# A change to a kernel

A Trainium2 kernel in raw Bass. Each change is traced through the code before it is run; then its result is given, and at the end why.

## The inputs

From the reference program:

~~~python
D_MODEL = 1024
BATCH = 1
SEQ = 512
DEPTH = 1
CTX_LEN = 256
GRID_W = 64
EPS = 1e-6
N_ATTN_HEADS = 8
ATTN_DH = 64
ATTN_DV = 2 * ATTN_DH
ATTN_QK_DIM = N_ATTN_HEADS * 2 * ATTN_DH
ATTN_V_DIM = N_ATTN_HEADS * ATTN_DV
ATTN_SCALE = ATTN_DH ** -0.5
ATTN_QBLOCK = 128
ROPE_THETA = 10000.0
ROPE_AXIS_DIM = ATTN_DH // 2
D_SSD = D_MODEL
SSD_HEADDIM = 64
SSD_HEADS = D_SSD // SSD_HEADDIM
SSD_GROUPS = 4
SSD_HPG = SSD_HEADS // SSD_GROUPS
SSD_STATE = 128
SSD_CONV_W = 3
SSD_CHUNK = 64
XBC_DIM = D_SSD + 2 * SSD_GROUPS * SSD_STATE
IN_SPLITS = (ATTN_QK_DIM, 2 * ATTN_QK_DIM, 2 * ATTN_QK_DIM + ATTN_V_DIM, 2 * ATTN_QK_DIM + ATTN_V_DIM + D_SSD, 2 * ATTN_QK_DIM + ATTN_V_DIM + D_SSD + XBC_DIM, 2 * ATTN_QK_DIM + ATTN_V_DIM + D_SSD + XBC_DIM + 2 * SSD_HEADS)
IN_COLS = IN_SPLITS[-1] + 2 * D_MODEL
N_EXPERTS = 64
EXPERT_FF = 256
SHARED_FF = 256
TOP_K = 8
N_EXPERT_GROUPS = 8
TOPK_GROUPS = 4
ROUTED_SCALE = 2.5
MOE_BLOCK = 128
DEPTH_2 = 2
N_MIXERS = 2
def setup_inputs(seed=0):
    out = dict(first_inputs(seed))
    for name, value in second_inputs(seed + 1).items():
        if name != "x":
            out[name + "_2"] = value
    return out
def setup_inputs(seed=0):
    import zlib
    import numpy as np
    out = dict(_drawn_inputs(seed))
    spreads = {}
    factors = {'lam_k2': 2.834,
     'd_skip': 2.707,
     'attn_norm_2': 2.748,
     'ffn_norm_2': 2.686,
     'a_q_norm_2': 8.0,
     'a_k_norm_2': 8.0,
     'b_gate_bias_f_2': 4.282,
     'b_gate_bias_b_2': 3.745,
     'b_out_norm_2': 6.084}
    for name, (base, spread) in spreads.items():
        noise = np.random.default_rng([zlib.crc32(name.encode()), seed]).standard_normal(out[name].shape)
        drawn = base * np.exp(spread * noise) if base else spread * noise
        out[name] = jnp.asarray(drawn.astype(out[name].dtype))
    for name, factor in factors.items():
        out[name] = (out[name] * factor).astype(out[name].dtype)
    return out
~~~

## The kernel

This version passes the check below. Parts that the changes do not touch are left out, as marked.

~~~python
from collections import Counter
from contextlib import ExitStack
import concourse.bass as bass
from concourse import mybir
from concourse.alu_op_type import AluOpType as ALU
ACT = mybir.ActivationFunctionType
AX = mybir.AxisListType
F32 = mybir.dt.float32
F32R = mybir.dt.float32r
BF16 = mybir.dt.bfloat16
I32 = mybir.dt.int32
U32 = mybir.dt.uint32
P = 128
D = 1024
KT = D // P
T = 512
TC = 256
TA = T + TC
TT = T // P
AT = TA // P
# ... lines 21 to 23 left out
E_N, E_F = 64, 256
# ... lines 25 to 40 left out
CH_DIL = CH_SH + 3
CH_DILO = CH_DIL + 36
# ... lines 43 to 51 left out
SPLIT = [c for first, n in RUNS.items() for c in range(first, first + n)]
LO_APART = (CH_FF0, CH_FF1)
VEC = {}
def _cols():
    at = 0
    for name, n in [("cc", 16), ("b_ada", 48), ("g_pre_mix", 8), ("g_post_mix", 8), ("g_pre_ffn", 8),
# ... lines 58 to 60 left out
        VEC[name] = (at, n)
        at += n
    return at
NVEC = _cols()
CONSTS = ["ident", "ones", "pair", "triu", "tril", "triu_strict", "gtriu", "gtril"]
# ... lines 66 to 75 left out
    "sh_silu", "rt_experts", "rt_turned", "rt_hot", "rt_listed", "rt_rows",
    "dt_act_link", "context_rebuilt", "dve_link", "wdt_hi", "wdt_lo", "dt_rows", "dt_rows_out", "dt_exps", "xbc_rebuilt", "ssd_skip", "ssd_cxw", "ssd_cstatemm", "ssd_cstate",
    "st_sq", "st_acc", "st_sums", "st_ln", "st_rs", "st_normed", "st_full_v", "st_full_s", "ada_gain",
# ... lines 79 to 85 stand in the diff
    "gla_zeroed", "lg_ln", "lg_out", "lg_rstd", "lg_silu", "lg_sq", "lg_sums", "lin_abs", "lin_evac",
    "lin_exp", "lin_gate", "lin_ln", "lin_raw", "lin_z", "lin_zt",
    "ff0_gated", "ff0_prod", "ff1_gated", "ff1_prod", "fn_sq", "fn_acc", "fn_hi", "fn_lo", "fn_ss", "fn_ln", "fn_rs",
# ... lines 89 to 95 left out
def two_blocks(nc, wstream, x_t, ctx_t, vecs, consts, rope_t, gmask_t, dmask_t, iota_t, w_dt, w_router,
               we_gu, we_down, w_z, w_gate_fb, h2, ys, x_saved, out_t, dbg, stop):
    ctx = ExitStack()
    with ctx:
        def sb(name, shape, dt=F32):
            return ctx.enter_context(nc.sbuf_tensor(name, shape, dt))
        made = {}
        def sem(name):
            if name in MOE_SEMS:
                name = BLOCK1_SEMS[6 + MOE_SEMS.index(name)]
            if name in BLOCK2_SEMS:
                name = BLOCK1_SEMS[BLOCK2_SEMS.index(name)]
            if name not in made:
                made[name] = ctx.enter_context(nc.semaphore(name))
            return made[name]
# ... lines 111 to 130 left out
        ps = ctx.enter_context(nc.psum_tensor("ps", [P, 8, 512], F32))
        pf = ps[:, :, :].rearrange("p b n -> p (b n)")
        def bank(b, n=512, off=0):
            return pf[:, b * 512 + off:b * 512 + off + n]
        def view(at, *dims):
            n = 1
            for d in dims:
                n *= d
            ap = arena[:, at:at + n]
            if len(dims) == 2:
                return ap.rearrange("p (a b) -> p a b", b=dims[1])
            if len(dims) == 3:
                return ap.rearrange("p (a b c) -> p a b c", b=dims[1], c=dims[2])
            return ap
# ... lines 145 to 149 left out
        def split(ap, *dims):
            if len(dims) == 2:
                return ap.rearrange("p (a b) -> p a b", b=dims[1])
            return ap.rearrange("p (a b c) -> p a b c", b=dims[1], c=dims[2])
        def v(name, a=0, n=None):
            at, m = VEC[name]
            return vec[:, at + a:at + a + (m if n is None else n)]
        C = {name: cst[:, i, :] for i, name in enumerate(CONSTS)}
        XT = view(0, KT, T)
        HT = view(4096, KT, T)
        R = 8192
# ... lines 161 to 184 left out
        def whalf(c, part):
            first = run_of(c)
# ... lines 187 to 189 left out
        def chunk_hi(act, c):
            arrived(act, c)
            if c - 2 >= run_of(c):
                act.wait_ge(sem("chunk_done"), c - 1)
            act.activation(whalf(c, 0), ring[:, c % NSLOT, :], ACT.Copy).then_inc(sem("chunk_hi"), 1)
        def chunk_lo(pool, c):
            pool.wait_ge(sem("chunk_hi"), SPLIT.index(c) + 1)
# ... lines 197 to 200 left out
        def product(pe, out, c, at, rhs, start, stop, n=P):
# ... lines 202 to 211 left out
        class Halved:
# ... lines 213 to 217 left out
            def high(self, act, i):
                act.activation(self.hi[i], self.src[i], ACT.Copy).then_inc(sem(self.name + "_hi"), 1)
# ... lines 220 to 247 left out
        def ada_scalar(act):
            act.wait_ge(sem("loaded"), 32)
            act.activation(cs[:, :, :], split(v("cc"), KT, 2), ACT.Silu).then_inc(sem("ada_silu"), 1)
            load_exp_ln(act)
            act.wait_ge(sem("lam_dots"), 1)
            act.activation(small[:, 2:4], small[:, 0:2], ACT.Exp).then_inc(sem("lam_exp"), 1)
# ... lines 254 to 260 left out
            act.activation(ADA_OUT[:, 0:D], ADA_ROWS[:, 0:D], ACT.Copy).then_inc(sem("ada_rows"), 1)
            for x, n, m in TOKENS:
                act.wait_ge(sem("st_sums"), m + 1)
                act.activation(RSTD[m], bank(6 + m, n), ACT.Ln, scale=1.0 / D, bias=epst[:, :]).then_inc(sem("st_ln"), 1)
                act.wait_ge(sem("st_ln"), m + 1)
                act.activation(RSTD[m], RSTD[m], ACT.Exp, scale=-0.5).then_inc(sem("st_rs"), 1)
            act.wait_ge(sem("chunk_done"), CH_ADA + 8)
            act.activation(ADA_OUT[:, D:2 * D], ADA_ROWS[:, D:2 * D], ACT.Copy).then_inc(sem("ada_rows"), 1)
            chunk_hi(act, CH_QKV)
        def ada_tensor(pe):
            def turn(half):
                pe.wait_ge(sem("ada_rows"), half + 1)
                for m in range(8 * half, 8 * half + 8):
                    mm = pe.matmul(bank(5, 2, 2 * m), ADA_OUT[:, m * P:m * P + P], C["ident"][0:2, 0:2],
                                   start=True, stop=True)
                return mm
            pe.wait_ge(sem("ada_silu"), 1)
            for n in range(8):
# ... lines 279 to 286 left out
                if n == 6:
                    for x, w, m in TOKENS:
                        pe.wait_ge(sem("st_acc"), 7 * m + 7)
                        pe.matmul(bank(6 + m, w), C["ones"], SQ_TOTAL[m], start=True, stop=True).then_inc(sem("st_sums"), 1)
            turn(1).then_inc(sem("mod_columns"), 1)
# ... lines 292 to 295 left out
            dve.tensor_tensor(fold[:, :], C["ident"][:, 0:E_N], C["ident"][:, E_N:P], ALU.add)
# ... lines 297 to 325 left out
                              ALU.add).then_inc(sem("mod_used"), 1)
            dve.wait_ge(sem("mod_used"), 16 * MOD_GROUPS + 1)
# ... lines 328 to 422 left out
        def swap_halves(sp, dst, src, done):
            for to in range(0, P, 32):
                at = to + 32 if to % 64 == 0 else to - 32
# ... lines 426 to 549 left out
        SC = small[:, 8:40]
        def da_tensor(pe):
            def scores(n, c):
                h, qt = divmod(n, TT)
                if n >= 1:
                    pe.wait_ge(sem("da_exp"), 2 * (n - 1) + c + 1)
                q = Q[64 * c:64 * c + 64, h, qt * P:qt * P + P]
                pe.matmul(bank(2 * c), q, K[64 * c:64 * c + 64, h, 0:512], start=True, stop=True)
                pe.matmul(bank(2 * c + 1, 256), q, K[64 * c:64 * c + 64, h, 512:TA], start=True,
                          stop=True).then_inc(sem("da_scores"), 1)
            def turn(n):
                if n >= 1:
                    pe.wait_ge(sem("da_turned"), n)
                pe.wait_ge(sem("da_diff"), n + 1)
                for t in range(AT):
                    mm = pe.transpose(bank(4, P, t * P), prob(n, 0)[:, t * P:t * P + P], C["ident"])
                mm.then_inc(sem("da_turn"), 1)
            def values(h):
                pe.wait_ge(sem("da_turned"), 4 * h + 4)
                if h >= 1:
                    pe.wait_ge(sem("da_head"), h)
                for t in range(AT):
                    mm = pe.matmul(bank(6), V[:, t, h * P:h * P + P], wT(h)[:, t, :], start=(t == 0),
                                   stop=(t == AT - 1))
                mm.then_inc(sem("da_values"), 1)
# ... lines 575 to 603 left out
                dve.reciprocal(s[:, 6:8], s[:, 4:6]).then_inc(sem("da_recip"), 1)
                dve.wait_ge(sem("da_recip"), n + 1)
# ... lines 606 to 628 left out
        def da_scalar(act):
            def turned(n):
                h, qt = divmod(n, TT)
                act.wait_ge(sem("da_turn"), n + 1)
                if h >= 2 and qt == 0:
                    act.wait_ge(sem("da_values"), h - 1)
                if n == TT:
                    act.wait_ge(sem("context_rebuilt"), 1)
                act.activation(wT(h)[:, :, qt * P:qt * P + P], split(bank(4, TA), AT, P),
                               ACT.Copy).then_inc(sem("da_turned"), 1)
# ... lines 639 to 649 left out
            def exponent(n, c):
                s = SC[:, 16 * (n % 2):16 * (n % 2) + 16]
                act.wait_ge(sem("da_bias"), 2 * n + c + 1)
                if n >= 2:
                    act.wait_ge(sem("da_turn"), n - 1)
                act.activation(prob(n, c), pf[:, 1024 * c:1024 * c + TA], ACT.Exp, scale=0.125,
                               bias=s[:, 2 + c:3 + c], accum_out=s[:, 4 + c:5 + c]).then_inc(sem("da_exp"), 1)
# ... lines 657 to 718 left out
        def part(a, j, base, n, lo, hi):
            at = base + j * n
            return a[:, at + lo:at + hi]
        def xbc_scalar(act):
# ... lines 723 to 734 left out
            for ch in range(8):
# ... lines 736 to 738 left out
                for j in range(2):
                    m = 2 * ch + j
                    for first, n, base in SEGS:
                        ins = act.activation(XBC[:, m, first:first + n], part(acc(ch), j, base, n, 0, n), ACT.Identity,
                                             scale=v("conv_w", 16 + m, 1), bias=v("conv_b", m, 1))
# ... lines 744 to 863 left out
        def ssd_tensor(pe):
# ... lines 865 to 876 left out
            def rows(m, q):
# ... lines 878 to 887 left out
            def turn(i, t, with_b):
                tok = slice(t * P, t * P + P)
                for j in range(KT):
                    mm = pe.transpose(bank(0, P, j * P), XBC[:, j, tok], C["ident"])
                mm.then_inc(sem("ssd_xturn"), 1)
                if with_b:
                    for g in range(SSD_G):
                        mm = pe.transpose(bank(2, P, g * P), XBC[:, 8 + g, tok], C["ident"])
                    mm.then_inc(sem("ssd_bturn"), 1)
            def context_state(t, d):
# ... lines 898 to 903 left out
                for g in range(SSD_G):
                    mm = pe.matmul(bank(4 + 2 * d + g // 2, 256, (g % 2) * 256), CBTOK[t][:, g * P:g * P + P],
                                   CXW[d][:, g * 256:g * 256 + 256], start=(t == 0 and g % 2 == 0), stop=(t == 1),
                                   skip_group_check=True)
                mm.then_inc(sem("ssd_cstatemm"), 1)
            def output(m):
                d = STEPS[m][0]
                for h in range(SSD_H):
                    if h % 8 == 0:
                        pe.wait_ge(sem("ssd_decay"), 2 * m + h // 8 + 1)
                        pe.wait_ge(sem("ssd_ce"), 2 * m + h // 8 + 1)
                    o = bank(half_bank(m, 0), P, (h // 2) * P)[64 * (h % 2):64 * (h % 2) + 64, :]
                    pe.matmul(o, XDT[:, 64 * h:64 * h + 64], DM[:, h, :], start=True, stop=False)
                    mm = pe.matmul(o, STATE[d][:, 64 * h:64 * h + 64], EC[:, h, :], start=False, stop=True)
                mm.then_inc(sem("ssd_ymm"), 1)
# ... lines 919 to 1186 left out
                sp.wait_ge(sem("mod_used"), 16 * q)
# ... lines 1188 to 1198 left out
                        dve.tensor_scalar(MOD_SUM[i], w, x, None, ALU.mult).then_inc(sem("mod_used"), 1)
                    else:
                        dve.wait_ge(sem("mod_used"), 16 * q + 2 * k + i - 1)
                        dve.scalar_tensor_tensor(MOD_SUM[i], w, x, MOD_SUM[i], ALU.mult,
                                                 ALU.add).then_inc(sem("mod_used"), 1)
        def mod_group_tensor(pe, q):
            pe.wait_ge(sem("mod_used"), 16 * (q + 1))
# ... lines 1206 to 1323 left out
        BEI = view(K0 + 32, MAXBLK).bitcast(I32)
# ... lines 1325 to 1377 left out
        def rt_tensor(pe):
            for k in range(KT):
                rows = slice(E_N * (k % 2), E_N * (k % 2) + E_N)
# ... lines 1381 to 1410 left out
            pe.matmul(bank(5, MAXBLK)[0:1], BECOL, C["ident"][:, 0:MAXBLK], start=True, stop=True).then_inc(sem("rt_turned"), 1)
# ... lines 1412 to 1517 left out
        def moe_sync(sp):
# ... lines 1519 to 1528 left out
            first = [sp.value_load(BEI[0:1, s:s + 1], min_val=0, max_val=E_N - 1) for s in range(2)]
# ... lines 1530 to 1559 left out
        def moe_tensor(pe):
            def turn(s):
                for k in range(KT):
                    mm = pe.transpose(bank(2 * s, P, k * P), XB[s][:, k * P:k * P + P], C["ident"])
                mm.then_inc(sem(f"moe_turn{s}"), 1)
# ... lines 1565 to 1616 left out
            for s in range(2):
                pe.wait_ge(sem(f"moe_x{s}"), 16)
                turn(s)
                pe.transpose(bank(6 + s, P), C["ident"], C["ident"]).then_inc(sem(f"moe_x_free{s}"), 1)
# ... lines 1621 to 1624 left out
        def moe_scalar(act):
            def high(s, j, loaded):
                act.wait_ge(sem(f"moe_w{s}{j}"), loaded)
                act.activation(expert_hi(s, j), expert_raw(s, j), ACT.Copy).then_inc(sem("moe_gu_hi"), 1)
            def turned(s, n):
                act.wait_ge(sem(f"moe_turn{s}"), n)
                act.activation(XBT[s][0], pf[:, 1024 * s:1024 * s + 1024], ACT.Copy).then_inc(sem(f"moe_xt_hi{s}"), 1)
# ... lines 1632 to 1634 left out
            def pair_of_blocks(i, back):
# ... lines 1636 to 1641 left out
                act.activation(HIDT[0], bank(6, 256), ACT.Copy).then_inc(sem("moe_hidt0"), 1)
# ... lines 1643 to 1647 left out
                act.activation(YO[0], pf[:, 0:1024], ACT.Copy).then_inc(sem("moe_y0"), 1)
                act.activation(small[:, 60:61], epst[:, :], ACT.Copy).then_inc(sem("moe_y_full0"), 1)
# ... lines 1650 to 1661 left out
        def moe_vector(dve):
# ... lines 1663 to 1666 left out
            def turned(s, n):
                dve.wait_ge(sem(f"moe_xt_hi{s}"), n)
                dve.tensor_tensor(XBT[s][1], pf[:, 1024 * s:1024 * s + 1024], XBT[s][0].bitcast(F32),
                                  ALU.subtract).then_inc(sem(f"moe_xt{s}"), 1)
# ... lines 1671 to 1673 left out
            def pair_of_blocks(i, back):
# ... lines 1675 to 1688 left out
                dve.tensor_copy(YO[1], pf[:, 1024:2048]).then_inc(sem("moe_y1"), 1)
# ... lines 1690 to 1741 left out
        def gather_tensor(pe):
# ... lines 1743 to 1748 left out
            for t in range(TT):
                pe.wait_ge(sem("g_used"), 8 * t + 8)
                for j in range(KT):
                    mm = pe.matmul(bank(j, P, t * P), H2TOK[:, t, j * P:j * P + P], C["ident"], start=False,
                                   stop=(t == TT - 1), skip_group_check=True)
            chunk_done(mm)
        def gather_scalar(act):
            act.wait_ge(sem("chunk_done"), CH_SH + 3)
            for j in range(KT):
                act.activation(F[:, j, :], bank(j), ACT.Copy)
# ... lines 1759 to 1761 left out
        OD = view(R, KT, T)
        def dq(hq, g):
            return view(R + 4096 + 9216 * (hq % 2) + 3072 * g, 2, T)
        def dk(hq, g):
            return view(R + 5120 + 9216 * (hq % 2) + 3072 * g, 2, T)
        def dv(hq, g):
            return view(R + 6144 + 9216 * (hq % 2) + 3072 * g, TT, 256)
# ... lines 1769 to 1807 stand in the diff
                sp.wait_ge(sem("dil_qn"), n + 1)
                swap_halves(sp, DSW, DQN, "dil_swapped")
        def dil_tensor(pe):
            def project(h, aside=None):
                hq, g, s, j = dil_half(h)
                c = CH_DIL + h // 2
                before = dil_norm(h - 1) if h else None
                def between(eighth):
                    if eighth == 2 and aside is not None:
                        aside()
                    if eighth == 4 and before is not None:
# ... lines 1819 to 1821 left out
                if h >= 2:
                    pe.wait_ge(sem("dil_evac"), h - 1)
# ... lines 1824 to 1839 left out
                if j == 0:
                    mm.then_inc(sem("dil_half"), 1)
                else:
                    chunk_done(mm)
            def pair_sums(n, h):
                pe.wait_ge(sem("dil_sq_lo"), n + 1)
                if n >= 1:
# ... lines 1847 to 1899 stand in the diff
                before, n = dil_norm(h - 1) if h else None, dil_norm(h)
                if before is not None:
                    rstd(before)
                if j == 0:
                    act.wait_ge(sem("dil_half"), h // 2 + 1)
                else:
                    act.wait_ge(sem("chunk_done"), CH_DIL + h // 2 + 1)
                    if h // 2 + 2 < 36:
                        chunk_hi(act, CH_DIL + h // 2 + 2)
                if n is None:
                    act.activation(dv(hq, g)[:, 2 * j:2 * j + 2, :].rearrange("p a b -> p (a b)"), bank(5 + h % 2),
                                   ACT.Copy).then_inc(sem("dil_evac"), 1)
                else:
                    if n >= 2:
                        act.wait_ge(sem("dil_qn"), n - 1)
                    if n >= 1:
                        act.wait_ge(sem("dil_ss"), n)
                    act.activation(DSQ, bank(5 + h % 2), ACT.Square)
                    act.activation(DSQ_HI, bank(5 + h % 2), ACT.Square).then_inc(sem("dil_sq"), 1)
                    act.activation(DRAWS[n % 2], bank(5 + h % 2), ACT.Copy).then_inc(sem("dil_evac"), 1)
            def rstd(n):
                act.wait_ge(sem("dil_ss"), n + 1)
                if n >= 1:
                    act.wait_ge(sem("dil_qn"), n)
# ... lines 1924 to 1961 stand in the diff
            for h in range(4 * NH):
                n = dil_norm(h)
                if n is not None:
                    pool.wait_ge(sem("dil_qn"), n + 1)
                    if n >= 1:
                        pool.wait_ge(sem("dil_out"), n)
                    pool.tensor_tensor(DCO, DQN, rope[:, 0, :], ALU.mult).then_inc(sem("dil_cos"), 1)
                if h % 2 == 1 and h // 2 + 2 < 36:
                    chunk_lo(pool, CH_DIL + h // 2 + 2)
            pool.wait_ge(sem("chunk_done"), CH_DIL + 36)
# ... lines 1972 to 1978 stand in the diff
                n = dil_norm(h)
                dve.wait_ge(sem("dil_rstd"), n + 1)
                if n >= 1:
                    dve.wait_ge(sem("dil_cos"), n)
                dve.scalar_tensor_tensor(DQN, DRAWS[n % 2], v(("a_q_norm", "a_k_norm")[s], g, 1), DRS,
                                         ALU.mult, ALU.mult).then_inc(sem("dil_qn"), 1)
            def square_low(h):
                n = dil_norm(h)
                dve.wait_ge(sem("dil_sq"), n + 1)
                dve.tensor_tensor(DSQ_LO, DSQ, DSQ_HI.bitcast(F32), ALU.subtract).then_inc(sem("dil_sq_lo"), 1)
            def rotated(h):
                hq, g, s, j = dil_half(h)
                n = dil_norm(h)
                dve.wait_ge(sem("dil_swapped"), 64 * (n + 1))
                dve.tensor_tensor(DSW, DSW, rope[:, 1, :], ALU.mult).then_inc(sem("dil_sin"), 1)
# ... lines 1994 to 2015 stand in the diff
                if h >= 2 and dil_norm(h - 2) is not None:
                    rotated(h - 2)
                if dil_norm(h - 1) is not None:
# ... lines 2019 to 2043 stand in the diff
        RS = view(R + 32256, T)
        ZT, WG = rope[:, 0, :], rope[:, 1, :]
        RCOL = small[:, 40:44]
        class Scaled:
# ... lines 2048 to 2051 left out
            def high(self, act, k):
                self.ready(act, k)
                act.activation(self.halves[0][k], XT[:, k, :], ACT.Identity, scale=self.gain(k)).then_inc(sem("fn_hi"), 1)
            def square(self, act, k):
                if k >= 2:
                    act.wait_ge(sem("fn_acc"), 7 * self.m + max(1, k - 2))
                elif self.m:
# ... lines 2059 to 2075 left out
            def sums(self, pe, at):
                pe.wait_ge(sem("fn_acc"), 7 * self.m + 7)
                pe.matmul(at, C["ones"], SQ_SUM, start=True, stop=True).then_inc(sem("fn_ss"), 1)
            def rstd(self, act, at):
                act.wait_ge(sem("fn_ss"), self.m + 1)
                act.activation(RS, at, ACT.Ln, scale=1.0 / D, bias=epst[:, :]).then_inc(sem("fn_ln"), 1)
                act.wait_ge(sem("fn_ln"), self.m + 1)
                act.activation(RS, RS, ACT.Exp, scale=-0.5).then_inc(sem("fn_rs"), 1)
            def scale_ready(self, eng):
                eng.wait_ge(sem("fn_rs"), self.m + 1)
        def project_out(name, base, at, hi_at):
# ... lines 2087 to 2101 left out
            def source_high(act, k):
                act.activation(hi[k], src[:, k, :], ACT.Copy).then_inc(sem(name + "_hi"), 1)
# ... lines 2104 to 2130 left out
        def swiglu(f, base, scaled, banks_free):
# ... lines 2132 to 2176 left out
            def scalar(act, after=None, next_chunk=None):
                load_exp_ln(act)
                scaled.rstd(act, bank(7))
                for part, (first, tiles, t0) in enumerate(parts):
                    for n in range(tiles):
# ... lines 2182 to 2186 left out
                        act.activation(FHL[0][n], FU[n % 2], ACT.Copy).then_inc(S("hid_hi"), 1)
# ... lines 2188 to 2200 left out
            def vector(dve, after=None):
                sums = 0
                scaled.scale_ready(dve)
                for part, (first, tiles, t0) in enumerate(parts):
# ... lines 2205 to 2208 left out
                    for n in range(tiles):
                        dve.wait_ge(sem("chunk_done"), first + n + 1)
# ... lines 2211 to 2222 left out
                    for o, b in enumerate(down_ends(tiles)):
                        if b % 16 == 15:
                            dve.wait_ge(sem("chunk_done"), first + tiles + b // 16 + 1)
# ... lines 2226 to 2238 left out
        LH = HHL
# ... lines 2240 to 2249 left out
        def lin_tensor(pe):
# ... lines 2251 to 2260 left out
            for n in range(8):
# ... lines 2262 to 2274 left out
                else:
                    for t in range(TT):
                        for k in range(KT):
                            tokens = [half[k][:, t * P:t * P + P] for half in LH]
# ... lines 2279 to 2290 left out
        def lin_scalar(act):
# ... lines 2292 to 2298 left out
            for n in range(8):
# ... lines 2300 to 2310 left out
                if n >= 4:
                    for t in range(TT):
                        ins = act.activation(LV[:, t, (n - 4) * 256:(n - 3) * 256], acc2(n)[:, t * 256:t * 256 + 256], ACT.Copy,
                                             scale=RCOL[:, t:t + 1])
# ... lines 2315 to 2318 left out
        def lin_vector(dve):
            la = LA.rearrange("p a b c -> p (a b c)")
            def evacuate(n):
                dve.wait_ge(sem("chunk_done"), CH_GLA + n + 1)
                dst = (LQ, LK)[n // 2][:, 2 * (n % 2):2 * (n % 2) + 2, :]
                dve.tensor_tensor(dst, split(acc2(n), 2, T), RS.unsqueeze(1).to_broadcast([P, 2, T]),
                                  ALU.mult).then_inc(sem("lin_evac"), 1)
# ... lines 2326 to 2394 left out
        def gla_tensor(pe):
# ... lines 2396 to 2423 left out
            def states(h):
# ... lines 2425 to 2427 left out
                for x, (d, i) in enumerate(KVS):
                    c = ORDER[d][i]
                    rows = slice(64 * (c % 2), 64 * (c % 2) + 64)
# ... lines 2431 to 2436 left out
            def output(h):
                pe.wait_ge(sem("gla_summed"), h + 1)
                pe.wait_ge(sem("gla_state"), len(KVS) * (h + 1))
                for t in range(TT):
                    o = bank(4 + t // 2, 256, (t % 2) * 256)
                    pe.matmul(o, AMS[:, t, :], LV[:, t, h * 256:h * 256 + 256], start=(t % 2 == 0), stop=False,
                              skip_group_check=True)
                    steps = [(c, d) for c in (2 * t, 2 * t + 1) for d in range(2) if c != ORDER[d][0]]
                    for c, d in steps:
                        mm = pe.matmul(o[64 * (c % 2):64 * (c % 2) + 64, :], QTLS[h % 2][d][:, c * GC:c * GC + GC],
                                       SIN[d][:, c, :], start=False, stop=(t % 2 == 1 and (c, d) == steps[-1]),
                                       skip_group_check=True)
                mm.then_inc(sem("gla_omm"), 1)
# ... lines 2450 to 2462 left out
        def gla_vector(dve):
# ... lines 2464 to 2485 left out
            def masks(h):
# ... lines 2487 to 2493 left out
                for odd in range(2):
                    rows = slice(64 * odd, 64 * odd + 64)
# ... lines 2496 to 2514 left out
        def gla_scalar(act):
# ... lines 2516 to 2544 left out
            act.activation(OG[:, 2 * GH - 2:2 * GH, :], split(bank(6, 1024), 2, T), ACT.Copy).then_inc(sem("gla_o"), 1)
# ... lines 2546 to 2579 left out
        def lgate_scalar(act):
            def rstd(g):
                act.wait_ge(sem("lg_sums"), g + 1)
                act.activation(LR[g], bank(6 + g % 2), ACT.Ln, scale=1.0 / 256, bias=epst[:, :]).then_inc(sem("lg_ln"), 1)
                act.wait_ge(sem("lg_ln"), g + 1)
                act.activation(LR[g], LR[g], ACT.Exp, scale=-0.5).then_inc(sem("lg_rstd"), 1)
# ... lines 2586 to 2731 left out
def program(nc, a, out_t, dbg=None, stop=None):
# ... lines 2733 to 2735 left out
    two_blocks(nc, a["wstream"], a["x_t"], a["ctx_t"], a["vecs"], a["consts"], a["rope_t"], a["gmask_t"],
               a["dmask_t"], a["iota_t"], a["w_dt"], a["w_router"], a["we_gu"], a["we_down"], a["w_z"],
               a["w_gate_fb"], h2, ys, x_saved, out_t, dbg, stop)
def _tables(np):
# ... lines 2740 to 2744 left out
    consts = np.stack(mats, axis=1).astype(np.float32)
    def cs(ang):
        ang = np.concatenate([ang, ang, ang, ang], axis=-1)
        sign = np.where(np.arange(P) % 64 < 32, -1.0, 1.0)[:, None]
        return np.stack([np.cos(ang).T, sign * np.sin(ang).T], axis=1).astype(np.float32)
    t = np.arange(T, dtype=np.float32)
    inv1 = np.float32(10000.0) ** (-np.arange(0, 32, 2, dtype=np.float32) / np.float32(32))
    ang1 = np.concatenate([np.floor(t / 64)[:, None] * inv1, (t % 64)[:, None] * inv1], axis=-1)
# ... lines 2753 to 2755 left out
    s, q = i[:, None] % 64, np.arange(64)[None, :]
    gmask = np.stack([s <= q, s > q], axis=1).astype(np.uint32)
    big = np.float32(-1e30)
# ... lines 2759 to 2765 stand in the diff
    import numpy as np
    import concourse.bacc as bacc
    from concourse.bass_utils import run_bass_kernel_spmd as launch
# ... lines 2769 to 2775 left out
    def ffn(gu, down):
        gu, out, t0 = chunks(gate_up(gu)), [], 0
        for n in FF_PARTS:
            b = down[t0 * P:(t0 + n) * P].reshape(n, P, 2, 4, P)
            first, last = b[:, :, 0].transpose(0, 2, 1, 3), b[:, :, 1].transpose(2, 0, 1, 3)
            b = np.concatenate([first.reshape(-1, P, P), last.reshape(-1, P, P)]).reshape(-1, 16, P, P)
            out += [gu[t0:t0 + n], b.transpose(0, 2, 1, 3).reshape(-1, P, CHW)]
            t0 += n
        return np.concatenate(out)
# ... lines 2785 to 2788 left out
    merge = np.stack([w.reshape(D, 4, 256) for w in (wg[:, :D], wa, wg[:, D:], wsd)], axis=2).reshape(D, -1)
# ... lines 2790 to 2816 left out
    consts, rope1, rope2, gmask, dmask = _tables(np)
# ... lines 2818 to 2844 left out
~~~

## The check

Each version is built for the chip and then run in the instruction-level simulator with its race detector on. The run must end, and the outputs must be finite and agree with the reference within bounds. A version can fail by a data race, a semaphore race, a deadlock, NaN or inf, wrong values, a read of memory that it has not written, or a refusal by the build. The simulator fills memory that was never written with NaN and refuses most reads of bytes that still belong to an earlier tile.

## Change 1, to the kernel above

~~~diff
--- before.py
+++ after.py
@@ -79,7 +79,7 @@
 )
 BLOCK2_SEMS = (
     "dil_proj", "dil_proj_hi", "dil_proj_lo", "gla_proj", "gla_proj_hi", "gla_proj_lo",
-    "dil_bias", "dil_cos", "dil_evac", "dil_exp", "dil_half", "dil_ln", "dil_o", "dil_out", "dil_prob",
+    "dil_bias", "dil_cos", "dil_evac", "dil_first", "dil_exp", "dil_half", "dil_ln", "dil_o", "dil_out", "dil_prob",
     "dil_pv", "dil_qn", "dil_recip", "dil_rstd", "dil_scores", "dil_sin", "dil_ss", "dil_turn",
     "dil_turned", "gla_attn", "gla_b", "gla_diff", "gla_eb", "gla_ekend", "gla_enb", "gla_k", "gla_kend",
     "gla_kturn", "gla_kturned", "gla_kv", "gla_last", "gla_masked", "gla_o", "gla_omm", "gla_q", "gla_state", "gla_summed",
@@ -1769,39 +1769,56 @@
         DH = (rounded_rows(R + 22528, KT), rounded_rows(4096, KT))
         DRAW, DQN, DCO, DSQ, DRS = (view(R + 26624 + 512 * b, T) for b in range(5))
         DSW = view(R + 32256, T)
-        dmask = split(view(R + 29184, 1536).bitcast(BF16), 4, TA)
-        DPB = [view(R + 30720, TA), view(R + 4096, TA)]
-        DPT = [view(R + 31488, AT, P), view(R + 4096 + TA, AT, P)]
+        LAST = 24
+        DPAIRS = 32
+        DPB = {(0, 0): view(R + 30720, TA), (0, 1): view(R + 4096, TA), (1, 0): view(R + 8192, TA), (1, 1): view(R + 9728, TA)}
+        DPT = {(0, 0): view(R + 31488, AT, P), (0, 1): view(R + 4096 + TA, AT, P),
+               (1, 0): view(R + 8192 + TA, AT, P), (1, 1): view(R + 9728 + TA, AT, P)}
+        DPT_EARLY = view(R + 3072, AT, P)
+        dmask_flat = view(R + 29184, 1536).bitcast(BF16)
+        dmask_turned = view(R + 33408, TA // 2).bitcast(BF16)
         DRAWS = (DRAW, view(R + 32768, T))
         DSQ_HI, DSQ_LO, PAIR = rounded(R + 33792, T), rounded(R + 34304, T), rounded(R + 33280, P)
         WZ = wrt[:, :, :].rearrange("p a b -> p (a b)")[:, 0:KT * 48]
         def dil_load_gpsimd(pool):
             pool.dma_start(rope[:, :, :], rope_t[1]).then_inc(sem("dil_loaded"), 16)
-            pool.dma_start(dmask, dmask_t).then_inc(sem("dil_loaded"), 16)
+            pool.dma_start(dmask_flat, dmask_t[:, 0:4 * TA]).then_inc(sem("dil_loaded"), 16)
+            pool.dma_start(dmask_turned, dmask_t[:, 4 * TA:5 * TA]).then_inc(sem("dil_loaded"), 16)
             pool.dma_start(WZ, w_z).then_inc(sem("dil_loaded"), 16)
             pool.dma_start(x_saved, XT).then_inc(sem("dil_loaded"), 16)
-            pool.wait_ge(sem("dil_loaded"), 64)
+            pool.wait_ge(sem("dil_loaded"), 80)
         norm(XT, T, None, lambda k: v("attn_norm", k, 1), halves=DH, phases4=True)
         phases[-1]["gpsimd"] = dil_load_gpsimd
         def acc2(n):
             return pf[:, (n % 2) * 1024:(n % 2) * 1024 + 1024]
-        NH, NU_Q = 18, 16
+        NH = 18
         def dil_half(h):
             return h // NH, h % NH // 6, h % 6 // 2, h % 2
         def dil_norm(h):
             hq, g, s, j = dil_half(h)
             return None if s == 2 else 12 * hq + 4 * g + 2 * s + j
-        def dil_share(u):
-            x = u % NU_Q
-            return range(NH * (u // NU_Q + 1) + x * NH // NU_Q, NH * (u // NU_Q + 1) + (x + 1) * NH // NU_Q)
-        LAST = 3 * NU_Q
-        DU = 4 * NU_Q
-        def dil_unit(u):
-            return u // NU_Q, (u // 4) % 4, u % 4
-        def score_bank(u):
-            return 5 * score_pair(u)
-        def score_pair(u):
-            return 1 if u >= LAST and u % 2 else 0
+        def dil_share(p):
+            x = p % 8
+            return list(range(NH * (p // 8 + 1) + x * NH // 8, NH * (p // 8 + 1) + (x + 1) * NH // 8))
+        def dil_pair(p):
+            return p // 8, (p // 4) % 2, p % 4
+        def dil_set(p):
+            return p % 2 if p >= LAST else 0
+        def dil_probs(p, c):
+            return DPB[dil_set(p), c if p >= LAST else 0]
+        def dil_turned(p, c):
+            return DPT_EARLY if c == 1 and p < LAST else DPT[dil_set(p), c]
+        def dil_scores(p, c):
+            at = 2560 * dil_set(p) + TA * c
+            return pf[:, at:at + TA]
+        def dil_mask(p, c):
+            r = p % 4
+            if c == 0:
+                return dmask_flat[:, TA * r:TA * r + TA]
+            return dmask_turned if r == 0 else dmask_flat[:, TA * r - 256:TA * r + 512]
+        DTURN = pf[:, 1536:1536 + TA]
+        def dil_values(p):
+            return pf[:, 2304 + P * (p % 2):2304 + P * (p % 2) + P]
         def dil_swap(sp, h):
             n = dil_norm(h)
             if n is not None:
@@ -1847,53 +1864,68 @@
                     pe.wait_ge(sem("dil_ln"), n)
                 pe.matmul(bank(7), PAIR, DSQ_HI, start=True, stop=False)
                 pe.matmul(bank(7), PAIR, DSQ_LO, start=False, stop=True).then_inc(sem("dil_ss"), 1)
-            def scores(u):
-                hq, hl, r = dil_unit(u)
-                rows, j, b = slice(64 * (hl % 2), 64 * (hl % 2) + 64), hl // 2, score_bank(u)
-                if u % NU_Q == 0:
+            def scores(p):
+                hq, j, r = dil_pair(p)
+                if p % 8 == 0:
                     pe.wait_ge(sem("dil_out"), 12 * hq + 12)
                     pe.wait_ge(sem("dil_evac"), NH * hq + NH)
-                if u >= 1:
-                    pe.wait_ge(sem("dil_exp"), u if u <= LAST else u - 1)
-                pe.matmul(bank(b), dq(hq, 0)[rows, j, r * P:r * P + P], dk(hq, 0)[rows, j, :], start=True, stop=True)
-                for g in (1, 2):
-                    mm = pe.matmul(bank(b + 1, P, P * (g - 1)), dq(hq, g)[rows, j, r * P:r * P + P],
-                                   dk(hq, g)[rows, j, r * P:r * P + P], start=True, stop=True)
-                mm.then_inc(sem("dil_scores"), 1)
-            def turn(u):
-                pe.wait_ge(sem("dil_prob"), u + 1)
-                if u >= 1:
-                    pe.wait_ge(sem("dil_turned"), u)
+                if p >= 1:
+                    pe.wait_ge(sem("dil_exp"), 2 * p if p <= LAST else 2 * p - 2)
+                def one(c, g, at):
+                    rows, tokens = slice(64 * c, 64 * c + 64), slice(r * P, r * P + P)
+                    keys = dk(hq, g)[rows, j, :] if g == 0 else dk(hq, g)[rows, j, tokens]
+                    out = dil_scores(p, c)[:, at:at + (T if g == 0 else P)]
+                    return pe.matmul(out, dq(hq, g)[rows, j, tokens], keys, start=True, stop=True)
+                one(0, 1, 512)
+                one(0, 2, 640).then_inc(sem("dil_first"), 1)
+                one(1, 0, 256)
+                one(0, 0, 0).then_inc(sem("dil_scores"), 1)
+                pe.wait_ge(sem("dil_first"), p + 1)
+                one(1, 1, 0)
+                one(1, 2, P).then_inc(sem("dil_scores"), 1)
+            def turn(p, c):
+                n = 2 * p + c
+                pe.wait_ge(sem("dil_prob"), n + 1)
+                if n >= 1:
+                    pe.wait_ge(sem("dil_turned"), n)
                 for t in range(AT):
-                    mm = pe.transpose(bank(2, P, t * P), DPB[score_pair(u)][:, t * P:t * P + P], C["ident"])
+                    mm = pe.transpose(DTURN[:, t * P:t * P + P], dil_probs(p, c)[:, t * P:t * P + P], C["ident"])
                 mm.then_inc(sem("dil_turn"), 1)
-            def values(u):
-                hq, hl, r = dil_unit(u)
-                pe.wait_ge(sem("dil_turned"), u + 1)
-                if u % 8 == 0 and u:
-                    pe.wait_ge(sem("dil_o"), u // 8)
-                o = pf[64 * (hl % 2):64 * (hl % 2) + 64, 2048 + r * P:2048 + r * P + P]
-                for t in range(AT):
-                    val = (dv(hq, 0)[:, t, 64 * hl:64 * hl + 64] if t < TT
-                           else dv(hq, t - TT + 1)[:, r, 64 * hl:64 * hl + 64])
-                    mm = pe.matmul(o, val, DPT[score_pair(u)][:, t, :], start=(t == 0), stop=(t == AT - 1))
-                mm.then_inc(sem("dil_pv"), 1)
+            def values(p):
+                hq, j, r = dil_pair(p)
+                pe.wait_ge(sem("dil_turned"), 2 * p + 2)
+                if p >= 2:
+                    pe.wait_ge(sem("dil_o"), p - 1)
+                for x in range(AT):
+                    for c in range(2):
+                        hl = 2 * j + c
+                        t = x if c == 0 else (x + TT) % AT
+                        val = (dv(hq, 0)[:, t, 64 * hl:64 * hl + 64] if t < TT
+                               else dv(hq, t - TT + 1)[:, r, 64 * hl:64 * hl + 64])
+                        mm = pe.matmul(dil_values(p)[64 * c:64 * c + 64, :], val, dil_turned(p, c)[:, x, :],
+                                       start=(x == 0), stop=(x == AT - 1), skip_group_check=True)
+                        if x == AT - 1:
+                            mm.then_inc(sem("dil_pv"), 1)
             for h in range(NH):
                 project(h)
-            for u in range(LAST):
-                scores(u)
-                for i, h in enumerate(dil_share(u)):
-                    project(h, (lambda: values(u - 1)) if u and i == 0 else None)
-                turn(u)
+            for p in range(LAST):
+                share = dil_share(p)
+                scores(p)
+                project(share[0], (lambda: values(p - 1)) if p else None)
+                turn(p, 0)
+                for h in share[1:]:
+                    project(h)
+                turn(p, 1)
             values(LAST - 1)
             scores(LAST)
-            for u in range(LAST, DU):
-                if u + 1 < DU:
-                    scores(u + 1)
-                if u > LAST:
-                    values(u - 1)
-                turn(u)
-            values(DU - 1)
+            for p in range(LAST, DPAIRS):
+                if p + 1 < DPAIRS:
+                    scores(p + 1)
+                if p > LAST:
+                    values(p - 1)
+                for c in range(2):
+                    turn(p, c)
+            values(DPAIRS - 1)
         def dil_scalar(act):
             def evacuate(h):
                 hq, g, s, j = dil_half(h)
@@ -1924,38 +1956,48 @@
                 act.activation(DRS, bank(7), ACT.Ln, scale=1.0 / 64, bias=epst[:, :]).then_inc(sem("dil_ln"), 1)
                 act.wait_ge(sem("dil_ln"), n + 1)
                 act.activation(DRS, DRS, ACT.Exp, scale=-0.5).then_inc(sem("dil_rstd"), 1)
-            def turned(u):
-                act.wait_ge(sem("dil_turn"), u + 1)
-                if u >= 1:
-                    act.wait_ge(sem("dil_pv"), u if u <= LAST else u - 1)
-                act.activation(DPT[score_pair(u)].rearrange("p a b -> p (a b)"), bank(2, TA),
-                               ACT.Copy).then_inc(sem("dil_turned"), 1)
-            def exponent(u):
-                s = SC[:, 4 * (u % 2):4 * (u % 2) + 4]
-                act.wait_ge(sem("dil_bias"), u + 1)
-                if u >= 1:
-                    act.wait_ge(sem("dil_turn"), u if u <= LAST else u - 1)
-                act.activation(DPB[score_pair(u)], bank(score_bank(u), TA), ACT.Exp, scale=-1.0,
+            def turned(p, c):
+                act.wait_ge(sem("dil_turn"), 2 * p + c + 1)
+                if 1 <= p <= LAST:
+                    act.wait_ge(sem("dil_pv"), 2 * p)
+                elif p >= LAST + 2:
+                    act.wait_ge(sem("dil_pv"), 2 * p - 2)
+                act.activation(dil_turned(p, c).rearrange("p a b -> p (a b)"), DTURN, ACT.Copy).then_inc(sem("dil_turned"), 1)
+            def exponent(p, c):
+                n = 2 * p + c
+                s = SC[:, 4 * (n % 4):4 * (n % 4) + 4]
+                act.wait_ge(sem("dil_bias"), n + 1)
+                if 1 <= n <= 2 * LAST:
+                    act.wait_ge(sem("dil_turn"), n)
+                elif p >= LAST + 2:
+                    act.wait_ge(sem("dil_turn"), n - 3)
+                act.activation(dil_probs(p, c), dil_scores(p, c), ACT.Exp, scale=-1.0,
                                bias=s[:, 1:2], accum_out=s[:, 2:3]).then_inc(sem("dil_exp"), 1)
             chunk_hi(act, CH_DIL)
             chunk_hi(act, CH_DIL + 1)
             act.activation(PAIR, C["pair"], ACT.Copy)
             for h in range(NH):
                 evacuate(h)
-            for u in range(LAST):
-                if u:
-                    turned(u - 1)
-                exponent(u)
-                for h in dil_share(u):
+            for p in range(LAST):
+                share = dil_share(p)
+                if p:
+                    turned(p - 1, 1)
+                exponent(p, 0)
+                evacuate(share[0])
+                turned(p, 0)
+                exponent(p, 1)
+                for h in share[1:]:
                     evacuate(h)
-            turned(LAST - 1)
-            for u in range(LAST, DU):
-                exponent(u)
-                if u > LAST:
-                    turned(u - 1)
-                if u in (LAST + 1, LAST + 3):
-                    chunk_hi(act, CH_DILO + (u - LAST) // 2)
-            turned(DU - 1)
+            turned(LAST - 1, 1)
+            for p in range(LAST, DPAIRS):
+                for c in range(2):
+                    exponent(p, c)
+                    if p > LAST:
+                        turned(p - 1, c)
+                if p in (LAST + 4, LAST + 5):
+                    chunk_hi(act, CH_DILO + p - LAST - 4)
+            for c in range(2):
+                turned(DPAIRS - 1, c)
         def dil_gpsimd(pool):
             chunk_lo(pool, CH_DIL)
             chunk_lo(pool, CH_DIL + 1)
@@ -1972,7 +2014,7 @@
             pool.dma_start(XT, x_saved).then_inc(sem("dil_loaded"), 16)
             chunk_lo(pool, CH_DILO)
             chunk_lo(pool, CH_DILO + 1)
-            pool.wait_ge(sem("dil_loaded"), 80)
+            pool.wait_ge(sem("dil_loaded"), 96)
         def dil_vector(dve):
             def normed(h):
                 hq, g, s, j = dil_half(h)
@@ -1994,22 +2036,25 @@
                 dve.wait_ge(sem("dil_sin"), n + 1)
                 dve.wait_ge(sem("dil_cos"), n + 1)
                 dve.tensor_tensor((dq, dk)[s](hq, g)[:, j, :], DSW, DCO, ALU.add).then_inc(sem("dil_out"), 1)
-            def masked_max(u):
-                s = SC[:, 4 * (u % 2):4 * (u % 2) + 4]
-                a = bank(score_bank(u), TA)
-                dve.wait_ge(sem("dil_scores"), u + 1)
-                dve.tensor_tensor_reduce(a, a, dmask[:, u % 4, :], -0.125, 3e38, ALU.add, ALU.min,
+            def masked_max(p, c):
+                n = 2 * p + c
+                s = SC[:, 4 * (n % 4):4 * (n % 4) + 4]
+                a = dil_scores(p, c)
+                dve.wait_ge(sem("dil_scores"), 2 * p + 2)
+                dve.tensor_tensor_reduce(a, a, dil_mask(p, c), -0.125, 3e38, ALU.add, ALU.min,
                                          s[:, 1:2]).then_inc(sem("dil_bias"), 1)
-            def probs(u):
-                s = SC[:, 4 * (u % 2):4 * (u % 2) + 4]
-                dve.wait_ge(sem("dil_exp"), u + 1)
+            def probs(p, c):
+                n = 2 * p + c
+                s = SC[:, 4 * (n % 4):4 * (n % 4) + 4]
+                dve.wait_ge(sem("dil_exp"), n + 1)
                 dve.reciprocal(s[:, 3:4], s[:, 2:3]).then_inc(sem("dil_recip"), 1)
-                dve.wait_ge(sem("dil_recip"), u + 1)
-                dve.tensor_scalar(DPB[score_pair(u)], DPB[score_pair(u)], s[:, 3:4], None, ALU.mult).then_inc(sem("dil_prob"), 1)
-            def output(q):
-                dve.wait_ge(sem("dil_pv"), 8 * q + 8)
-                dve.tensor_copy(OD[:, q, :].rearrange("p (u r) -> p r u", r=4),
-                                split(bank(4), 4, P)).then_inc(sem("dil_o"), 1)
+                dve.wait_ge(sem("dil_recip"), n + 1)
+                dve.tensor_scalar(dil_probs(p, c), dil_probs(p, c), s[:, 3:4], None, ALU.mult).then_inc(sem("dil_prob"), 1)
+            def output(p):
+                hq, j, r = dil_pair(p)
+                dve.wait_ge(sem("dil_pv"), 2 * p + 2)
+                dve.tensor_copy(OD[:, 2 * hq + j, :].rearrange("p (u r) -> p r u", r=4)[:, r, :],
+                                dil_values(p)).then_inc(sem("dil_o"), 1)
             def step(h, with_square=True):
                 if with_square and dil_norm(h - 1) is not None:
                     square_low(h - 1)
@@ -2019,25 +2064,33 @@
                     normed(h - 1)
             for h in range(1, NH):
                 step(h)
-            for u in range(LAST):
-                first = dil_share(u)[0]
-                if dil_norm(first - 1) is not None:
-                    square_low(first - 1)
-                masked_max(u)
-                probs(u)
-                if u % 8 == 0 and u:
-                    output(u // 8 - 1)
-                for h in dil_share(u):
-                    step(h, h != first)
-            output(LAST // 8 - 1)
-            masked_max(LAST)
-            for u in range(LAST, DU):
-                if u + 1 < DU:
-                    masked_max(u + 1)
-                probs(u)
-                if u % 8 == 0 and u > LAST:
-                    output(u // 8 - 1)
-            output(DU // 8 - 1)
+            for p in range(LAST):
+                share = dil_share(p)
+                if dil_norm(share[0] - 1) is not None:
+                    square_low(share[0] - 1)
+                for c in range(2):
+                    masked_max(p, c)
+                probs(p, 0)
+                step(share[0], False)
+                if dil_norm(share[0]) is not None:
+                    square_low(share[0])
+                probs(p, 1)
+                if p:
+                    output(p - 1)
+                step(share[1], False)
+                for h in share[2:]:
+                    step(h)
+            output(LAST - 1)
+            for c in range(2):
+                masked_max(LAST, c)
+            for p in range(LAST, DPAIRS):
+                for c in range(2):
+                    if p + 1 < DPAIRS:
+                        masked_max(p + 1, c)
+                    probs(p, c)
+                if p > LAST:
+                    output(p - 1)
+            output(DPAIRS - 1)
         phases.append(dict(tensor=dil_tensor, scalar=dil_scalar, vector=dil_vector, gpsimd=dil_gpsimd))
         SQB = [view(R + 30720 + 512 * i, T) for i in range(2)]
         SQ_SUM = view(R + 31744, T)
@@ -2759,7 +2812,7 @@
     m0 = [np.where(np.abs(phased[None, :] - (4 * i + r)[:, None]) <= 64, 0, big) for r in range(4)]
     m1 = np.where(np.abs(i[None, :] - i[:, None]) <= 64, 0, big)
     m2 = np.where((i[None, :] - i[:, None]) % 4 == 0, 0, big)
-    dmask = np.concatenate([m for r in range(4) for m in (m0[r], m1, m2)], axis=1)
+    dmask = np.concatenate([m for r in range(4) for m in (m0[r], m1, m2)] + [m1, m2, m0[0]], axis=1)
     return consts, cs(ang1), cs(ang2), gmask, dmask
 def kernel(**inputs):
     import ml_dtypes
~~~

### Trace

1. Hunks in order.
- BLOCK2_SEMS gains "dil_first"; later names shift one place in `BLOCK1_SEMS`.
- DPB and DPT become four buffers each; new `DPT_EARLY` at R+3072 and `dmask_turned` at R+33408; one more load, waits 80 and 96.
- 32 pairs p of two heads c replace 64 units. Scores sit at 2560·set+768·c, `DTURN` at 1536, `dil_values` at 2304+128·(p%2).
- `scores`, `turn`, `values`, `turned`, `exponent`, `masked_max`, `probs`, `output` and the loops of three engines are rewritten.
- The host `dmask` gains 768 columns.

2. Semaphore map. `BLOCK1_SEMS[BLOCK2_SEMS.index(name)]` needs one more entry, and each shifted name inherits another block-1 semaphore. The length of `BLOCK1_SEMS`, the resets between phases and the declaration of `dmask_t` are left out. Loads: five DMAs give 80, the XT reload 96; both waits match.

3. PSUM map, columns of `pf`, 512 per bank.
- Set 0: c=0 is 0..767, c=1 is 768..1535 (banks 0 to 2).
- `DTURN` is 1536..2303: bank 3 and the first half of bank 4.
- `dil_values` is 2304..2431 or 2432..2559: the second half of bank 4.
- Set 1 is 2560..4095 (banks 5 to 7), used only for p ≥ 25.
- Matmul outputs: `one(1, 0, 256)` is 1024..1535, exactly bank 2; for set 1, 3584..4095, bank 7. `one(0, 1, 512)` is 512..639. None crosses a bank.
Two new sharings appear: the heads share bank 1 (bank 6 in set 1), and `DTURN` shares bank 4 with the values. Before, the turn used banks 2 and 3, and bank 4 held values alone.

4. Row tiles in bank 1. c=0 uses rows 0..63, c=1 rows 64..127. The Trainium skill, "PSUM — Partial Sum Buffer", says different row tiles must not write one bank at once. `pe.wait_ge(sem("dil_first"), p + 1)` stands before `one(1, 1, 0)` and is met by the completion of `one(0, 2, 640)`. The matmuls between go to banks 2 and 0, so this is ordered.

5. Bank 1, Vector against Scalar. Vector runs `masked_max(p, 0)` then `masked_max(p, 1)`, both after `dil_scores` ≥ 2p+2. At p=0:
- `masked_max(0, 0)` raises `dil_bias` to 1.
- `exponent(0, 0)` waits only on `dil_bias` ≥ 1 (n=0, no `dil_turn` wait) and reads columns 0..767, banks 0 and 1, 128 partitions.
- `masked_max(0, 1)` has its wait on `dil_scores` ≥ 2 already met, and reads and writes columns 768..1535, banks 1 and 2, 128 partitions.
Does anything hold one behind the other? `masked_max(0, 1)` has no wait on `dil_exp`; Vector's first such wait is in `probs(0, 0)`, after it. `exponent(0, 0)` waits for 1, not 2. The loads of PAIR and `evacuate(0..17)` ahead of it on Scalar depend on nothing Vector does after `masked_max(0, 0)`. `exponent(0, 0)` is released by the completion of `masked_max(0, 0)`, and `masked_max(0, 1)` stands next in Vector's queue. The same skill page states that two engines on one bank and quadrant collide even on disjoint columns, with wrong reads and dropped writes. This is an unordered pair on bank 1. At p=5, `exponent(5, 0)` waits `dil_bias` ≥ 11 and `dil_turn` ≥ 10, neither of which follows `masked_max(5, 1)`; the pair recurs.

6. Bank 4, early trips. Users: `turn` (Tensor write), `turned` (Scalar read), `values` (Tensor write), `output` (Vector read). At p=1 Tensor runs `scores(1)`, `values(0)` inside the projection, `turn(1, 0)`, `turn(1, 1)`.
- `values(0)` waits `dil_turned` ≥ 2, and `turned(1, 0)` follows `dil_turn` ≥ 3, so Scalar is clear of it.
- Vector runs `probs(1, 1)` (`dil_prob` = 4), then `output(0)`, reading 2304..2431 after `dil_pv` ≥ 2, long met.
- `turn(1, 1)` waits `dil_prob` ≥ 4 and `dil_turned` ≥ 3, with no wait on `dil_o`. It writes 2048..2303 in its last two transposes.
`project(share[1:])` sits ahead of it. `dil_share(1)` is x=1: 18+2..18+3, so h = 20, 21. `project(21)` calls `pair_sums` for norm of h=20, which waits `dil_sq_lo`; that comes from `square_low(share[0])`, before `probs(1, 1)`. No printed line puts `output(0)` before `turn(1, 1)`: a second unordered pair, Tensor write with Vector read on bank 4.

7. Deadlock in the early loop? p=0, share 18, 19.
- Tensor: `scores(0)`, `project(18)`, `turn(0, 0)` needs `dil_prob` 1, which needs `dil_exp` 1, which needs `dil_bias` 1; all reachable.
- Scalar: `evacuate(18)`, `turned(0, 0)` needs `dil_turn` 1; `exponent(0, 1)` needs `dil_turn` 1.
- `project(19)` needs `square_low(18)`, issued after `step(18, False)`; h=17 is a value half, so only small waits. `probs(0, 1)` needs `dil_exp` 2, available after `turned(0, 0)`.
- `turn(0, 1)` gives `dil_turn` 2; `turned(0, 1)` runs at p=1; `scores(1)` needs `dil_exp` 2.
No cycle in the printed waits; the position of `dil_swap` on the sync queue is left out.

8. Late loop. `scores(25)` waits `dil_exp` 48 and writes banks 5 to 7; `turned(23, 1)` and the last `evacuate` reads of banks 5 and 6 are covered through `dil_evac` ≥ 72 in `scores(24)`. `exponent(24, 1)`, n=49, has no turn wait and writes DPB[0,1] at R+4096, inside dq(0,0), last used for hq=2; scores(23) completed before `dil_bias` 50. At p=31 `turned(31, c)` waits `dil_pv` 60, and `output(31)` waits 64 = 2·32. The counts close. Bank 4 is shared again: `output(p - 1)` against `turn(p, 1)` and `turned`.

9. SBUF buffers.
- `DPT_EARLY` R+3072..3839 is OD[:, 6, :] and half of OD[:, 7, :]. `output(24)` writes OD[:, 6] after `dil_pv` 50, later than `values(23)`, its last reader.
- `dmask_turned` R+33408..33791 fits between PAIR (ends 33408) and DSQ_HI (33792).
- With c sharing DPB[0,0] early, `exponent(p, 1)` waits `dil_turn` ≥ 2p+1, the turn of c=0.

10. Values. c=1 lays out g1, g2, g0. The flat slice 768r−256..768r+512 is m1, m2, m0[r]; r=0 uses the appended copy. `t = (x + TT) % AT` gives 4, 5, 0, 1, 2, 3, matching that layout. The interleaved groups in `values` write partitions 0..63 and 64..127, different quadrants, so neither group's `start` clears the other's bits; no transpose lies between them on Tensor.

11. Weighing. Counts, layouts and SBUF reuse close. The missing ordering in step 5 exists on every schedule and is met at p=0: Scalar reads bank 1 while Vector reads and writes it. Step 6 adds a bank 4 conflict from p=1. Both pairs touch disjoint columns, so the report depends on tracking by bank. The unseen `BLOCK1_SEMS` length could stop the build earlier, but no printed line shows that. The forecast is a PSUM bank conflict reported as a data race.

Verdict before the run: it fails with a data race (chance of passing: 30 in 100).

### Result

The version failed with a data race.

~~~text
PsumBankConflict: PSUM bank conflict (core 0): Activation READ(ps) and the earlier DVE WRITE(ps) both use PSUM bank 1, partitions 0-31, and nothing orders them: the earlier instruction is DVE instruction #1541 and engine Activation is only synchronized with DVE instructions through #1540.
Prior Instruction I-20335 : DVE TENSOR_TENSOR_REDUCE_ADD_MIN wait:S[da_recip]>=2 out=[dt.float32@ps_set+768:[[4096, 128], [1, 768]], dt.float32@small_set+13:[[64, 128], [1, 1]]] in=[dt.float32@ps_set+768:[[4096, 128], [1, 768]], dt.bfloat16@arena_set+83200:[[86016, 128], [1, 768]], 300000000000000000000000000000000000000, -0.125] isa_opcode=174 verify=True op_name=TENSOR_TENSOR_REDUCE_ADD_MIN rd1_en=True subdim=0 shape=CustomDveShape.TTSS imm2=0.0 row=1 perf_max=0 stateful=False 
Current Instruction I-16489 : ACT Activation wait:S[mod_used]>=1 out=[dt.float32@arena_set+38912:[[43008, 128], [1, 768]], dt.float32@small_set+10:[[64, 128], [1, 1]]] in=[dt.float32@ps_set:[[4096, 128], [1, 768]], dt.float32@small_set+9:[[64, 128], [1, 1]], -1, 0] func=ActivationFunctionType.Exp  update:S[ada_silu]++1
~~~

## Trying a fix

Step 5 found this: at p=0 the Activation read `ps`[0:768] is `exponent(0, 0)`, and DVE #1541, at `ps_set+768`, is `masked_max(0, 1)`. `exponent` must await both maxima. `turn` must await `dil_o`, for step 6's sibling on bank 4.

~~~diff
--- before.py
+++ after.py
@@ -1887,4 +1887,6 @@
                 n = 2 * p + c
                 pe.wait_ge(sem("dil_prob"), n + 1)
+                if p and (c == 1 or p >= LAST):
+                    pe.wait_ge(sem("dil_o"), p)
                 if n >= 1:
                     pe.wait_ge(sem("dil_turned"), n)
@@ -1967,5 +1969,5 @@
                 n = 2 * p + c
                 s = SC[:, 4 * (n % 4):4 * (n % 4) + 4]
-                act.wait_ge(sem("dil_bias"), n + 1)
+                act.wait_ge(sem("dil_bias"), 2 * p + 2)
                 if 1 <= n <= 2 * LAST:
                     act.wait_ge(sem("dil_turn"), n)
~~~

Both maxima now precede either exponent, clearing bank 1 and its twin, bank 6. Early, `output(p - 1)` follows `turned(p, 0)` through `dil_exp` and precedes `turn(p, 1)`; from LAST it precedes both turns. New waits risk a cycle, but `output(p - 1)` needs only `values(p - 1)` and the probabilities of pair p, none of which needs a turn held behind it. Left-out semaphore code remains the main risk. Chance of passing: 84 in 100.

The patched version passed the check.

The run confirms that the patched version builds, finishes and agrees with the reference; it was not run on a chip. The patch cures the fault and gives up the overlap of `exponent(p, 0)` with `masked_max(p, 1)`. The `dil_o` wait was not tested alone. "needs only `values(p - 1)` and the probabilities of pair p" is false: on Vector, `output(p - 1)` also follows `square_low` and `step(share[0], False)` early and `masked_max(p + 1, c)` late. That none of these is held by the new waits rests partly on left-out lines of `project` and of the sync queue; the run shows only that it ended.

## Why change 1 failed

The rule, from the Trainium skill, "PSUM — Partial Sum Buffer": two engines may not use one bank and quadrant unordered, even on disjoint columns. Before the change, one unit's scores had their banks alone, the turn used banks 2 and 3, and bank 4 held values alone. By the same page a chip would be harmed when the two overlap: `PSUM_COLLISION`, status 1004, and mostly wrong reads (not run).

The trace in hindsight. Step 5 decided it.

Step 8 is false in "`turned(23, 1)` and the last `evacuate` reads of banks 5 and 6 are covered through `dil_evac` ≥ 72". Scalar issues `turned(LAST - 1, 1)` after `evacuate(71)`, so 72 does not cover it. It reads `DTURN`, banks 3 and 4, and `values(23)` waits for it with `dil_turned` ≥ 48.

Step 8 also names too little in "`output(p - 1)` against `turn(p, 1)` and `turned`": from p=25 `turn(p, 0)` is unordered against `output(p - 1)` as well, since late exponents no longer wait for it.

The failing run settles two doubts of steps 2 and 11: the build accepted the longer semaphore list, and conflicts are tracked by bank. Steps 6 and 7 rested on left-out lines for where `project` calls `pair_sums`. Step 6's bank 4 pair was not reached in that run; the patched version orders it.

To carry over. When a change moves or packs PSUM regions, list the banks in which two regions share a 32-partition quadrant, and check that each engine's access there is ordered against the other engines' accesses to the neighbouring region, not only to its own.
